# A change to a kernel

A Trainium2 kernel in Tile for eight cores. Each change is traced through the code before it is run; then its result is given, and at the end why.

## The inputs

From the reference program:

~~~python
D_MODEL = 2048
BATCH = 1
SEQ = 256
DEPTH = 1
D_INNER_A = 3 * D_MODEL // 2
HEAD_DIM_A = 64
N_HEADS_A = D_INNER_A // HEAD_DIM_A
N_GROUPS_A = 8
HEADS_PER_GROUP = N_HEADS_A // N_GROUPS_A
D_STATE_A = 128
CONV_A = 4
CHUNK = 256
CONV_DIM_A = D_INNER_A + 2 * N_GROUPS_A * D_STATE_A
D_S5 = D_MODEL // 2
S5_GROUP = 16
N_GROUPS_S5 = D_S5 // S5_GROUP
S5_STATE = 64
D_FF = 256 * ((8 * D_MODEL // 3 + 255) // 256)
CONV_FFN = 3
EPS = 1e-6
DT_MIN = 1e-3
DT_MAX = 1e-1
EIG_MAX = -1e-4
IN_COLS = D_INNER_A + CONV_DIM_A + N_HEADS_A + D_S5 + 2 * D_MODEL
kernel_name = "hybrid_ssd_s5_gated_convffn"
~~~

The reference program's inputs, by name, type and shape, before any split over the cores:

~~~text
x: bfloat16 [1, 256, 2048]
norm_mix_w: bfloat16 [1, 2048]
w_in: bfloat16 [1, 2048, 13360]
conv_a_w: bfloat16 [1, 4, 5120]
conv_a_b: bfloat16 [1, 5120]
dt_bias: bfloat16 [1, 48]
a_log: bfloat16 [1, 48]
d_a: bfloat16 [1, 48]
norm_a_w: bfloat16 [1, 3072]
w_proj_a: bfloat16 [1, 3072, 2048]
s5_lam_re: bfloat16 [1, 64, 64]
s5_lam_im: bfloat16 [1, 64, 64]
s5_log_dt: bfloat16 [1, 64]
s5_b_re: bfloat16 [1, 64, 64, 16]
s5_b_im: bfloat16 [1, 64, 64, 16]
s5_c_re: bfloat16 [1, 64, 16, 64]
s5_c_im: bfloat16 [1, 64, 16, 64]
s5_d: bfloat16 [1, 1024]
w_s5_glu: bfloat16 [1, 1024, 4096]
w_out: bfloat16 [1, 2048, 2048]
norm_ffn_w: bfloat16 [1, 2048]
w_up: bfloat16 [1, 2048, 11264]
conv_ffn_w: bfloat16 [1, 3, 11264]
conv_ffn_b: bfloat16 [1, 11264]
w_down: bfloat16 [1, 5632, 2048]
norm_final_w: bfloat16 [2048]
~~~

## The kernel

This version passes the check below. Parts that the changes do not touch are left out, as marked.

~~~python
import math
from contextlib import ExitStack
import concourse.bass as bass
from concourse import mybir
from concourse.libnrt import PhysicalAddress, get_dma_mask_from_physical, logical_to_physical_core_id
AX = ("core_a", "core_b", "hbm")
BF = mybir.dt.bfloat16
F32 = mybir.dt.float32
F32R = mybir.dt.float32r
OP = mybir.AluOpType
AF = mybir.ActivationFunctionType
GROUPS = [list(range(8))]
EPS = 1e-6
MAGIC = 12582912.0
TWO_PI = 6.283185
def input_shard_spec():
    return {
        "w_proj_a": (None, None, AX),
        "w_out": (None, None, AX),
        "w_down": (None, AX, None),
        "s5_lam_re": (None, AX, None),
        "s5_lam_im": (None, AX, None),
# ... lines 23 to 34 left out
def kernel(tc, ins, outs, dbg=None):
    nc = tc.nc
    V, S, G, T, SP = nc.vector, nc.scalar, nc.gpsimd, nc.tensor, nc.sync
    dbg = dbg or (lambda name, ap: None)
    ET = mybir.EngineType
    pid = SP.partition_id()
    def after(dma, *insts):
        for i in insts:
            tc.add_manual_dep(
                dma.ins,
                i.ins.name,
                mybir.DependencyInfo(mybir.DependencyClass.Sync, mybir.DependencyReason.DATA),
                reason="paced load",
            )
    with ExitStack() as st:
# ... lines 50 to 53 left out
        def mmt(shape, name):
            return pp.tile(shape, F32, name=name, tag="mm", bufs=4)
        def auxt(shape, name, dt=F32):
            return pp.tile(shape, dt, name=name, tag="aux", bufs=2)
        def trt(shape, name, dt=BF):
            return pp.tile(shape, dt, name=name, tag="tr", bufs=2)
        def small(shape, name, dt=BF):
            return cp.tile(shape, dt, name=name)
        x_ext = ins["x"][0].rearrange("(t p) d -> p t d", p=128)
        x_sb = [wp.tile([128, 2048], BF, name=f"x_sb{t}", tag=f"hall{t}") for t in range(2)]
# ... lines 64 to 70 left out
        loads = []
        def paced(out, in_, depth=2):
            d = SP.dma_start(out=out, in_=in_)
            if depth and len(loads) >= depth:
                after(d, loads[-depth])
            loads.append(d)
            return d
        def load_cols(name, base, n, tags, depth=0):
            step = 16 // len(tags)
            ts = []
            for i, tag in enumerate(tags):
                t = wp.tile([128, step, n], BF, name=f"{name}{i}", tag=tag)
                paced(t[:], w_in_v[:, i * step : (i + 1) * step, bass.ds(pid * n + base, n)], depth)
                ts.append(t)
            return ts
        w_xs = [wp.tile([128, 8, 384], BF, name=f"w_xs{h}", tag=f"wup0{h}") for h in range(2)]
        for c in range(4):
            paced(w_xs[c // 2][:, 4 * (c % 2) : 4 * (c % 2) + 4], w_in_v[:, 4 * c : 4 * c + 4, bass.ds(pid * 384 + 3072, 384)], 0)
        w_ut = wp.tile([128, 16, 128], BF, name="w_u", tag="s5all")
        for i in range(2):
            paced(w_ut[:, 8 * i : 8 * i + 8], w_in_v[:, 8 * i : 8 * i + 8, bass.ds(pid * 128 + 8240, 128)], 0)
        w_dt = load_cols("w_dt", 8192, 6, ["w_dt"])[0]
        w_Bt = wp.tile([128, 16, 128], BF, name="w_B", tag="mall0")
        for i in range(2):
            paced(w_Bt[:, 8 * i : 8 * i + 8], w_in_v[:, 8 * i : 8 * i + 8, bass.ds(pid * 128 + 6144, 128)], 3)
        w_B = [w_Bt]
        w_C = load_cols("w_C", 7168, 128, ["mall1"], 3)
# ... lines 98 to 100 left out
        identf = cp.tile([128, 128], F32, name="identf")
        onesf = cp.tile([128, 128], F32, name="onesf")
        ident = cp.tile([128, 128], BF, name="ident")
        ones = cp.tile([128, 128], BF, name="ones")
        tri2 = cp.tile([128, 2, 128], BF, name="tri2")
        tri = tri2[:, 0]
        suf = cp.tile([128, 128], BF, name="suf")
        mneg = cp.tile([128, 3, 128], BF, name="mneg")
        blk = cp.tile([128, 128], F32, name="blk")
        e2 = cp.tile([2, 2, 64], BF, name="e2")
        tcol = cp.tile([128, 256], F32, name="tcol", tag="yg")
        pws = cp.tile([128, 4], F32, name="pws")
        bbd = cp.tile([128, 2, 4, 32], BF, name="bbd")
        parv = cp.tile([128, 4, 2, 16], F32, name="parv")
        raws = [cp.tile([128, 3 + 256], BF, name=f"raw{i}", tag=f"raw{i}") for i in range(5)]
# ... lines 116 to 125 left out
        zt = cp.tile([128, 256], BF, name="zt")
        V.memset(zt[:], 0.0)
        def warm(n):
            wps = pp.tile([128, 256], F32, name="warm", tag="mm", bufs=4)
            for _ in range(n):
                T.matmul(wps[:], lhsT=zt[:, 0:128], rhs=zt[:], start=True, stop=True)
        G.dma_start(out=ld2[:], in_=ins["s5_log_dt"][0].rearrange("(j g) -> g j", g=2), allow_slow_non_contiguous=True)
        G.affine_select(identf[:], onesf[:], pattern=[[-1, 128]], compare_op=OP.is_equal, fill=0.0, base=0, channel_multiplier=1)
        V.tensor_copy(ident[:], identf[:])
        G.dma_start(out=rowA[0:4], in_=ins["s5_lam_re"][0].rearrange("(j g) p -> j (g p)", g=2))
        G.dma_start(out=rowA[4:8], in_=ins["s5_lam_im"][0].rearrange("(j g) p -> j (g p)", g=2))
# ... lines 137 to 145 left out
        G.dma_start(out=dtb[:], in_=ins["dt_bias"][0].partition_broadcast(128))
        G.dma_start(out=alog[:], in_=ins["a_log"][0].partition_broadcast(128))
# ... lines 148 to 154 left out
        def rsqrt(out, sums, n, cols, name):
            ms = cp.tile([128, cols], F32, name=name + "_ms")
            V.tensor_scalar(ms[:], sums, 1.0 / n, EPS, OP.mult, OP.add)
            G.tensor_tensor(out, ms[:], pws[:, 0:cols], OP.pow)
        pcN = cp.tile([128, 16], F32, name="pcN")
# ... lines 160 to 165 left out
        def s4(name):
            return cp.tile([128, 4], F32, name="s5_" + name)
        xwT = [wp.tile([128, 8, 256], BF, name=f"xwT{i}", tag=f"part{i}") for i in range(2)]
        def xT(c):
# ... lines 170 to 174 left out
            if c < 3:
# ... lines 176 to 178 left out
                )
            else:
                for k in range(4):
                    S.activation(xwT[1][:, 4 + k, :], ps[:, k], AF.Copy, scale=nmT[:, 12 + k : 13 + k])
        ssx = cp.tile([128, 2, 2], F32, name="ssx")
        sq_junk = cp.tile([128, 1024], BF, name="sq_junk", tag="pa")
        def square(c, t):
            S.activation(sq_junk[:], x_sb[t][:, c * 1024 : c * 1024 + 1024], AF.Square, accum_out=ssx[:, t, c : c + 1])
        re, dts, davf = s4("re"), s4("dts"), cp.tile([128, 3], F32, name="davf")
        av, trn, rnd, thr = s4("a"), s4("trn"), s4("rnd"), s4("thr")
        rv, th2, sb, shb = s4("r"), s4("th2"), s4("sb"), s4("shb")
        expA = cp.tile([128, 6], F32, name="expA")
        q = cp.tile([128, 4, 256], F32, name="q", tag="q")
        qn = cp.tile([128, 4, 256], F32, name="qn", tag="yall1")
        fs = cp.tile([128, 4, 256], F32, name="fs", tag="fs")
# ... lines 194 to 203 left out
        pcA = cp.tile([128, 8], F32, name="pcA")
# ... lines 205 to 207 left out
        def xs_quarter(c):
            for j in range(3):
                for kt in range(4 * c, 4 * c + 4):
                    T.matmul(
                        xs_ps[j][:], lhsT=w_xs[kt // 8][:, kt % 8, 128 * j : 128 * j + 128], rhs=xwT[kt // 8][:, kt % 8, :],
                        start=(kt == 0), stop=(kt == 15),
                    )
# ... lines 215 to 221 left out
        ss1 = cp.tile([128, 2], F32, name="ss1")
        V.reduce_sum(ss1[:], ssx[:], axis=mybir.AxisListType.X)
        rs1 = cp.tile([128, 2], F32, name="rs1")
# ... lines 225 to 240 left out
        G.dma_start(out=da2[:, 0:3], in_=ins["d_a"][0].rearrange("(j g) -> g j", g=2), allow_slow_non_contiguous=True)
# ... lines 242 to 256 left out
        G.dma_start(out=rowB[0:1], in_=ins["s5_d"][0:1])
        G.dma_start(out=rowB[1:4], in_=ins["norm_a_w"][0].rearrange("(j p) -> j p", p=128))
        G.dma_start(out=rowB[4:6], in_=ins["norm_ffn_w"][0].rearrange("(j p) -> j p", p=128))
        V.tensor_tensor(t3[:], re[:], re[:], OP.mult)
        def row_bcast(col, n, name):
            dg = cp.tile([128, n, 128], F32, name=name + "_dg", tag="g3_")
            ps = auxt([128, n, 128], name + "_ps")
            for i in range(n):
                V.tensor_scalar(dg[:, i], identf[:], col[:, i : i + 1], None, OP.mult)
                T.matmul(ps[:, i], lhsT=onesf[:].bitcast(F32R), rhs=dg[:, i].bitcast(F32R), start=True, stop=True)
            return ps
        def inproj(w, c0, name, between=None):
            ps = mmt([128, 256], name)
            for kt in range(16):
                T.matmul(ps[:], lhsT=w[kt // (16 // len(w))][:, kt % (16 // len(w)), c0 : c0 + 128], rhs=xwT[kt // 8][:, kt % 8, :], start=(kt == 0), stop=(kt == 15))
                if between and kt in between:
                    between[kt]()
            return ps
        def half_in(ps, w, h):
            for kt in range(8 * h, 8 * h + 8):
                T.matmul(ps[:], lhsT=w[:, kt, :], rhs=xwT[h][:, kt % 8, :], start=(kt == 0), stop=(kt == 15))
        rsb1 = cp.tile([128, 2, 128], F32, name="rsb1")
# ... lines 279 to 292 left out
        def d6(name, dt=F32):
            return cp.tile([128, 2, 6], dt, name=name)
# ... lines 295 to 299 left out
        sinT = cp.tile([128, 4, 256], BF, name="sinT")
        cosT = cp.tile([128, 4, 256], BF, name="cosT")
# ... lines 302 to 323 left out
        u_bf = cp.tile([128, 256], BF, name="u_bf")
# ... lines 325 to 328 left out
        pr = [cp.tile([128, 4, 16], F32, name=f"bpr{i}") for i in range(4)]
# ... lines 330 to 333 left out
        for g2 in range(2):
            ph = slice(64 * g2, 64 * g2 + 64)
            cs = slice(16 * g2, 16 * g2 + 16)
            V.tensor_tensor(bbd[ph, 0, :, cs], pr[0][ph], pr[1][ph], OP.subtract)
            V.tensor_tensor(bbd[ph, 1, :, cs], pr[2][ph], pr[3][ph], OP.add)
        vrow = cp.tile([128, 6, 128], BF, name="vrow")
        D = cp.tile([128, 6, 2, 128], BF, name="D", tag="D")
        bu = wp.tile([128, 2, 4, 256], BF, name="bu", tag="rsv1")
        def bu_tile(j):
            ps = auxt([128, 2, 256], f"bu{j}")
            js = slice(32 * j, 32 * j + 32)
            for i in range(2):
                T.matmul(ps[:, i], lhsT=bT[js, i, :], rhs=u_bf[js, :], start=True, stop=True, tile_position=(32 * j, 0))
            S.activation(bu[:, :, j, :], ps[:], AF.Copy)
        cawb = cp.tile([128, 5, 4], BF, name="cawb")
        V.tensor_copy(cawb[:], psC[:, :, 0:4])
        caw = cp.tile([128, 5, 5], F32, name="caw")
        V.tensor_copy(caw[:], psC[:, :, 0:5])
        diag = wp.tile([128, 5, 4, 128], BF, name="diag", tag="rsv0")
# ... lines 353 to 364 left out
        def s5t(name, tag):
            return cp.tile([128, 4, 256], BF, name="s5_" + name, tag=tag)
        pa, pb, pc, pd = (s5t(n, n) for n in ("pa", "pb", "pc", "pd"))
        vr, vi = pa, pc
        def rotate(h):
            hs = slice(2 * h, 2 * h + 2)
            V.tensor_tensor(pa[:, hs], bu[:, 0, hs], cosT[:, hs], OP.mult)
            V.tensor_tensor(pb[:, hs], bu[:, 1, hs], sinT[:, hs], OP.mult)
            V.tensor_tensor(pc[:, hs], bu[:, 1, hs], cosT[:, hs], OP.mult)
            V.tensor_tensor(vr[:, hs], pa[:, hs], pb[:, hs], OP.add)
        par = cp.tile([128, 2], F32, name="par")
        pj = cp.tile([128, 128], F32, name="pj", tag="gth")
        bT = cp.tile([128, 2, 128], BF, name="bT")
# ... lines 378 to 396 left out
        ncol = cp.tile([128, 2, 6], F32, name="ncol")
        V.tensor_scalar(ncol[:], col_ps[:, 0:2], -1.0, None, OP.mult)
        usx = cp.tile([128, 6], F32, name="usx")
        S.activation(usx[:], col_ps[:, 2], AF.Exp)
        dtu = cp.tile([128, 6], F32, name="dtu")
        r2 = {}
        def decay(h):
            R = auxt([128, 2, 128], f"R{h}")
            T.matmul(R[:], lhsT=ident[:], rhs=mneg[:, 0:2], start=True, stop=False)
            for t in range(2):
                T.matmul(R[:, t], lhsT=dabf[:, t, h : h + 1].to_broadcast([128, 128]), rhs=tri, start=False, stop=(t == 1))
            if h % 4 == 0:
                r2[0] = trt([128, 4, 128], f"Rv{h}", F32)
            T.matmul(r2[0][:, h % 4], lhsT=dabf[:, 1, h : h + 1].to_broadcast([128, 128]), rhs=tri, start=True, stop=True)
            for t in range(2):
                S.activation(D[:, h, t], R[:, t], AF.Exp, bias=ncol[:, t, h : h + 1])
            if h in (3, 5):
                S.activation(vrow[:, 4 * (h // 4) : h + 1], r2[0][:, 0 : h % 4 + 1], AF.Exp)
        at = lambda f, i: (lambda: f(i))
        G.tensor_tensor(pd[:], bu[:, 0], sinT[:], OP.mult)
        cbd = cp.tile([128, 2, 2, 64], BF, name="cbd")
# ... lines 418 to 423 left out
        ps = inproj(w_C, 0, "C", {k: at(decay, n) for n, k in enumerate((0, 2, 5, 8, 11, 14))})
        wr, wi = bu[:, 0], bu[:, 1]
        def scan(w, v, j):
            V.tensor_tensor_scan(w[:, j], rv[:, j : j + 1].to_broadcast([128, 256]), v[:, j], 0.0, OP.mult, OP.add)
# ... lines 428 to 435 left out
        def zmix(j, ps):
            zr = cp.tile([128, 256], BF, name=f"zr{j}", tag="zr", bufs=2)
            V.tensor_tensor(zr[:], ps[:], rsb1f, OP.mult)
            zs = cp.tile([128, 256], BF, name=f"zs{j}")
            return lambda: S.activation(zs[:], zr[:], AF.Silu) and zs
        def conv(i, name):
            cps = mmt([128, 256], name + "_c")
            for j in range(4):
                T.matmul(cps[:], lhsT=diag[:, i, j, :], rhs=raws[i][:, j : j + 256], start=(j == 0), stop=(j == 3))
            o = cp.tile([128, 256], BF, name=name + "_s")
            S.activation(o[:], cps[:], AF.Silu, bias=caw[:, i, 4:5])
            dbg(name, o[:])
            return o
        def zmm(j, between=None):
            return inproj(w_z, 128 * j, f"z{j}", between)
        z0_ps = zmm(0)
        cT = cp.tile([128, 3, 128], BF, name="cT")
        ps = trt([128, 2, 128], "cT")
# ... lines 454 to 461 left out
        pcB = cp.tile([128, 6], F32, name="pcB")
# ... lines 463 to 475 left out
        cbs = cp.tile([128, 3, 128], BF, name="cbs")
# ... lines 477 to 482 left out
        Xdt = cp.tile([128, 2, 6, 64], BF, name="Xdt")
        Xu = cp.tile([128, 6, 64], BF, name="Xu")
        xt_ps = []
        def mk_xsT():
            for t in range(2):
                ps = trt([128, 6, 64], f"xsT{t}")
                for j in range(3):
                    T.transpose(ps[:, 2 * j : 2 * j + 2, :], xs[j][:, t * 128 : (t + 1) * 128], ident[:])
                xt_ps.append(ps)
        y5 = auxt([128, 256], "y5")
        def mk_y5():
            for n, (p, c) in enumerate(((p3, 2), (p2, 1), (p1, 0), (p4, 2))):
                for j in range(4):
                    js = slice(32 * j, 32 * j + 32)
                    T.matmul(y5[js, :], lhsT=cT[:, c, js], rhs=p[:, j], start=(n == 0), stop=(n == 3), tile_position=(0, 32 * j))
        z1_ps = zmm(1, {3: mk_xsT, 7: mk_y5})
        s5all = wp.tile([128, 8, 256], BF, name="s5all", tag="s5all")
        yall = [cp.tile([128, 8, 3, 128], BF, name=f"yall{t}", tag=f"yall{t}") for t in range(2)]
        class Exchange:
            def __init__(self, dsts):
                self.cm = tc.collective(replica_groups=GROUPS, shared_outs=list(dsts), sems=len(dsts))
                self.cc = self.cm.__enter__()
                self.n = 0
            def send(self, dst, src, **kw):
                sem = self.cc.sems[self.n]
                self.n += 1
                inc = self.cc.remote_dma_broadcast_einops(dst, src, remote_sem=sem, **kw)
                self.cc.wait_inc(sem, inc, acquire=[dst])
# ... lines 511 to 525 left out
            def close(self):
                self.cm.__exit__(None, None, None)
        mall = [wp.tile([128, 2, 8, 128], BF, name=f"mall{t}", tag=f"mall{t}") for t in range(2)]
        hall = [wp.tile([128, 8, 129], F32, name=f"hall{t}", tag=f"hall{t}") for t in range(2)]
        hres = [wp.tile([128, 256], BF, name=f"hres{t}", tag=f"hres{t}") for t in range(2)]
        rsvt = [wp.tile([128, 2048], BF, name=f"rsv{t}", tag=f"rsv{t}") for t in range(2)]
        PC = {(0, 0): (0, 0, 128), (0, 1): (0, 128, 128), (1, 0): (1, 0, 128), (1, 1): (1, 128, 96), (1, 2): (1, 224, 32)}
        rsv = {}
        for t, q in PC:
            _, f0_, w = PC[t, q]
            rsv[t, q] = rsvt[t][:, 8 * f0_ : 8 * (f0_ + w)].rearrange("p (c f) -> p c f", c=8)
        fl = [yall[t][:].rearrange("p a b c -> p (a b c)") for t in range(2)]
        fall0, fall1 = (fl[t][:, 0:2048].rearrange("p (r f) -> p r f", r=8) for t in range(2))
# ... lines 539 to 545 left out
        M = cp.tile([128, 6, 2, 128], BF, name="M", tag="q")
        Mv = cp.tile([128, 6, 128], BF, name="Mv", tag="fs")
        yg = cp.tile([128, 256], F32, name="yg", tag="yg")
        g2_, g3_, gth = (cp.tile([128, 256], F32, name=n, tag=n) for n in ("g2_", "g3_", "gth"))
        s5send = cp.tile([128, 256], BF, name="s5send")
        def mk_M(t):
            V.tensor_tensor(M[:, :, t], D[:, :, t], cbs[:, 2 * t].unsqueeze(1).to_broadcast([128, 6, 128]), OP.mult)
        def mk_X(t):
            V.tensor_tensor(Xdt[:, t], xt_ps[t][:], dtv[:, t].unsqueeze(2).to_broadcast([128, 6, 64]), OP.mult)
# ... lines 555 to 568 left out
        y3 = cp.tile([128, 3, 256], BF, name="y3")
        y3n = cp.tile([128, 3, 256], BF, name="y3n")
        ysqs, y2s = [], []
        def y_gate(j):
            V.tensor_tensor(y3[:, j], y2s[j][:], zs[j][:], OP.mult)
            ysq = cp.tile([128, 256], BF, name=f"ysq{j}", tag=f"raw{j}")
            S.activation(ysq[:], y3[:, j], AF.Square)
            ysqs.append(ysq)
        for j in range(3):
            yps = (mmt if j < 2 else auxt)([128, 256], f"yps{j}")
            for hh in range(2):
                h = 2 * j + hh
                hp = slice(64 * hh, 64 * hh + 64)
                T.matmul(yps[hp, 0:128], lhsT=Xdt[:, 0, h, :], rhs=M[:, h, 0, :], start=True, stop=True)
                T.matmul(yps[hp, 128:256], lhsT=Xdt[:, 1, h, :], rhs=M[:, h, 1, :], start=True, stop=False)
                T.matmul(yps[hp, 128:256], lhsT=Xu[:, h, :], rhs=Mv[:, h, :], start=False, stop=True)
            y2 = cp.tile([128, 256], BF, name=f"y2_{j}", tag="y2_", bufs=2)
            V.scalar_tensor_tensor(y2[:], xs[j][:], davf[:, j : j + 1], yps[:], OP.mult, OP.add)
            dbg(f"ssd{j}", y2[:])
            y2s.append(y2)
            if j:
                y_gate(j - 1)
            if j == 1:
                zs.append(zmix(2, z2_ps)())
        y_gate(2)
        V.scalar_tensor_tensor(s5send[:], gth[:], 1.0, yg[:], OP.add, OP.mult)
        ex.send(s5all[:], s5send[:], repeat="R p f -> S p R f")
        gates = [cp.tile([128, 2, 256], BF, name=f"gate{n}") for n in range(2)]
        sg_ = [cp.tile([128, 2, 256], BF, name=f"sg{n}_") for n in range(2)]
        def gate_mm(n, t, between=None):
            ps = mmt([128, 2, 128], f"g{n}{t}")
            w = (w_ga, w_gb)[n]
            for j in range(2):
                for kt in range(16):
                    if between and (j, kt) in between:
                        between[(j, kt)]()
                    T.matmul(
                        ps[:, j], lhsT=w[kt // 8][:, kt % 8, 128 * j : 128 * j + 128],
                        rhs=xwT[kt // 8][:, kt % 8, t * 128 : (t + 1) * 128], start=(kt == 0), stop=(kt == 15),
                    )
            return ps
        def gate_evict(n, t, ps):
            ts = slice(t * 128, (t + 1) * 128)
            gr = cp.tile([128, 2, 128], BF, name=f"g{n}{t}_r", tag="zr", bufs=2)
            op = V.tensor_tensor(gr[:], ps[:], rsb1[:, t : t + 1, :].to_broadcast([128, 2, 128]), OP.mult)
            S.activation(gates[n][:, :, ts], gr[:], AF.Tanh, scale=0.5)
            c = 0.125 if n else 0.5
            G.tensor_scalar(sg_[n][:, :, ts], gates[n][:, :, ts], c, c, OP.mult, OP.add)
            return op
        gp = gate_mm(0, 0)
        rsy = cp.tile([128, 2], F32, name="rsy")
        def y_sums():
            for t in range(2):
                for j in range(3):
                    T.matmul(ssy[:, t : t + 1], lhsT=ysqs[j][:, t * 128 : (t + 1) * 128], rhs=ones[:, 0:1], start=(j == 0), stop=(j == 2))
            rsqrt(rsy[:], ssy[:], 384, 2, "rsy")
        rsybs = []
        gp1 = gate_mm(1, 0, {(0, 4): y_sums, (1, 12): lambda: rsybs.append(row_bcast(rsy, 2, "rsyb"))})
        for j in range(3):
            S.activation(y3n[:, j], y3[:, j], AF.Copy, scale=pcB[:, 1 + j : 2 + j])
        gate_evict(0, 0, gp)
        gp = gp1
        rsyb = rsybs[0]
        for t in range(2):
            ysend = cp.tile([128, 3, 128], BF, name=f"ysend{t}")
            if t == 0:
                for j in range(3):
                    V.tensor_tensor(ysend[:, j], y3n[:, j, 0:128], rsyb[:, 0], OP.mult)
                    ex.send(yall[0][:, :, j], ysend[:, j], repeat="R p f -> S p R f")
            else:
                ysop = V.tensor_tensor(
                    ysend[:], y3n[:, :, 128:256], rsyb[:, 1].unsqueeze(1).to_broadcast([128, 3, 128]), OP.mult
                )
                ex.send(yall[1][:], ysend[:], repeat="R p j f -> S p R j f")
        gate_evict(1, 0, gp)
        id8 = cp.tile([8, 16, 8], BF, name="id8")
        V.tensor_copy(id8[:], ident[0:8, 0:8].unsqueeze(1).to_broadcast([8, 16, 8]))
        sga, sgb = sg_
        ws5 = [wp.tile([128, 8, 256], BF, name=f"ws5_{i}", tag=f"wdn{i}") for i in range(2)]
        s5v = ins["w_s5_glu"][0].rearrange("(k p) c -> p k c", p=128)
        for i in (1, 0):
            paced(ws5[i][:], s5v[:, :, bass.ds(pid * 256 + i * 2048, 256)], 3)
        wpj = [wp.tile([128, 12, 256], BF, name=f"wpj{i}", tag=f"wdn{2 + i}") for i in range(2)]
        pjv = ins["w_proj_a"][0].rearrange("(k p) c -> p k c", p=128)
        for i in range(2):
            paced(wpj[i][:], pjv[:, 12 * i : 12 * i + 12, :], 3)
        x_own = cp.tile([128, 2, 256], BF, name="x_own")
        SP.dma_start(out=x_own[:], in_=x_ext[:, :, bass.ds(pid * 256, 256)])
        wout = wp.tile([128, 16, 256], BF, name="wout")
        wov = ins["w_out"][0].rearrange("(k p) c -> p k c", p=128)
        for k0 in (0, 8):
            k1 = (8, 12)[k0 // 8]
            paced(wout[:, k0:k1, :], wov[:, k0:k1, :], 3)
        rowF = small([4, 2, 704], "rowF")
        for p0, p1_, src in ((0, 3, ins["conv_ffn_w"][0]), (3, 4, ins["conv_ffn_b"])):
            SP.dma_start(
                out=rowF[p0:p1_], in_=src.rearrange("j (i c) -> j i c", i=2)[:, :, bass.ds(pid * 704, 704)]
            )
        rowFt = small([4, 2, 64], "rowFt")
        V.tensor_copy(rowFt[:], rowF[:, :, 640:704])
        nlw = small([8, 256], "nlw")
        SP.dma_start(out=nlw[:], in_=ins["norm_final_w"].rearrange("(c f) -> c f", c=8))
        wup = []
        upv = ins["w_up"][0].rearrange("(k p) c -> p k c", p=128)
        def load_up(a, n, tag, parts=1):
            pair = [[], []]
            for gv in range(2):
                for h in range(2):
                    t = wp.tile([128, 8, n], BF, name=f"wup{a}_{gv}{h}", tag=f"{tag}{gv}{h}")
                    for q in range(parts):
                        k0, k1 = q * 8 // parts, (q + 1) * 8 // parts
                        paced(t[:, k0:k1], upv[:, 8 * h + k0 : 8 * h + k1, bass.ds(pid * 704 + (gv * 5632 + a), n)], 1 + parts)
                    pair[gv].append(t)
            wup.append(pair)
        after(paced(wout[:, 12:16, :], wov[:, 12:16, :]), ysop)
        nld = len(loads)
        load_up(0, 384, "wup", 2)
        loads_a = loads[nld:]
        bval = cp.tile([128, 2, 256], BF, name="bval")
        def s5_glu(t, between=None, hook=None):
            ts = slice(t * 128, (t + 1) * 128)
            pz = {}
            for i, nm in ((1, "g"), (0, "v")):
                if between and i == 0:
                    between()
                pz[i] = mmt([128, 2, 128], f"s5{nm}{t}")
                for j in range(2):
                    for kt in range(8):
                        T.matmul(pz[i][:, j], lhsT=ws5[i][:, kt, j * 128 : (j + 1) * 128], rhs=s5all[:, kt, ts], start=(kt == 0), stop=(kt == 7))
                if hook and i == 0:
                    hook()
            tg = cp.tile([128, 2, 128], BF, name=f"tg{t}", tag="zr", bufs=2)
            S.activation(tg[:], pz[1][:], AF.Tanh, scale=0.25)
            tv = cp.tile([128, 2, 128], BF, name=f"tv{t}", tag="y2_", bufs=2)
            V.scalar_tensor_tensor(tv[:], tg[:], 1.0, sgb[:, :, ts], OP.add, OP.mult)
            V.tensor_tensor(bval[:, :, ts], pz[0][:], tv[:], OP.mult)
        def ya(t, hook=None):
            ts = slice(t * 128, (t + 1) * 128)
            for j in range(2):
                mps = mmt([128, 128], f"ya{t}{j}")
                for n in range(24):
                    kt = n // 8 + 3 * (n % 8)
                    if hook and (j, n) == (0, 10):
                        hook()
                    yop = T.matmul(
                        mps[:], lhsT=wpj[kt // 12][:, kt % 12, j * 128 : (j + 1) * 128], rhs=yall[t][:, kt // 3, kt % 3, :],
                        start=(n == 0), stop=(n == 23),
                    )
                    if (t, j, n) == (1, 0, 8):
                        after(loads_a[6], yop)
                m1 = cp.tile([128, 128], BF, name=f"m1_{t}{j}", tag="y2_", bufs=2)
                V.tensor_tensor(m1[:], mps[:], sga[:, j, ts], OP.mult)
                if j == 0:
                    msend = cp.tile([128, 2, 128], BF, name=f"msend{t}")
                mop = V.tensor_tensor(msend[:, j], m1[:], bval[:, j, ts], OP.add)
                if (t, j) == (0, 1):
                    after(loads_a[2], mop)
                if t == 0:
                    ex.send(mall[0][:, j], msend[:, j], repeat="R p f -> S p R f")
                elif j == 1:
                    ex.send(mall[1][:], msend[:], repeat="R p j f -> S p j R f")
        hbs = [cp.tile([128, 256], BF, name=f"hb{t}", tag=f"raw{3 + t}") for t in range(2)]
        hps = [None, None]
        def h_mm(t, lo, hi):
            if lo == 0:
                hps[t] = mmt([128, 256], f"h{t}")
            for kt in range(lo, hi):
                T.matmul(hps[t][:], lhsT=mall[t][:, kt // 8, kt % 8, :], rhs=wout[:, 2 * (kt % 8) + kt // 8, :], start=(kt == 0), stop=(kt == 15))
        def h_send(t):
            hb = hbs[t]
            V.tensor_tensor(hb[:], hps[t][:], x_own[:, t, :], OP.add)
            dbg(f"h{t}", hb[:])
            hsend = cp.tile([128, 129], F32, name=f"hsend{t}")
            hj = cp.tile([128, 256], BF, name=f"hj{t}", tag="hj", bufs=2)
            S.activation(hj[:], hb[:], AF.Square, accum_out=hsend[:, 128:129])
            hw = hsend[:, 0:128].bitcast(BF)
            ps = trt([128, 2, 128], f"hT{t}")
            for j in range(2):
                T.transpose(ps[:, j], hb[:, j * 128 : (j + 1) * 128], ident[:])
            for j in range(2):
                hop = V.tensor_scalar(hw[:, j * 128 : (j + 1) * 128], ps[:, j], pcB[:, 4 + j : 5 + j], None, OP.mult)
            if t == 0:
                after(loads_b[0], hop)
            for c0, c1 in ((0, 64), (64, 129)) if t == 0 else ((0, 129),):
                ex.send(hall[t][:, :, c0:c1], hsend[:, c0:c1], repeat="R p f -> S p R f")
        wdn = [[None, None], [None, None]]
        wd = ins["w_down"][0]
        def load_wdn():
            for ch in range(2):
                cs = slice(1024 * ch, 1024 * ch + 1024)
                for kh in range(2):
                    t = wp.tile([128, 3, 1024], BF, name=f"wdn{kh}{ch}", tag=f"wdn{2 * ch + kh}")
                    wdn[kh][ch] = t
                    if kh + ch == 0:
                        paced(t[:, 0], wd[0:128, cs], 3)
                        paced(t[:, 1:3], wd[128:384, cs].rearrange("(k p) c -> p k c", p=128), 3)
                    elif kh == 0:
                        paced(t[:], wd[0:384, cs].rearrange("(k p) c -> p k c", p=128), 3)
                    else:
                        paced(t[:, 0:2], wd[384:640, cs].rearrange("(k p) c -> p k c", p=128), 3)
                        paced(t[:, 2], wd[576:704, cs], 3)
        gate_evict(0, 1, gate_mm(0, 1))
        s5_glu(0)
        wl_ps = auxt([128, 256], "wl_ps")
        T.matmul(wl_ps[:], lhsT=id8[:].rearrange("p a b -> p (a b)"), rhs=nlw[:], start=True, stop=True)
        wl = cp.tile([128, 256], F32, name="wl", tag="ghalf")
        S.activation(wl[:], wl_ps[:], AF.Copy)
        psF = trt([128, 6, 2, 4], "psF")
        cfw = cp.tile([128, 6, 2, 4], F32, name="cfw")
        for i in range(5):
            for gv in range(2):
                T.transpose(psF[:, i, gv, :], rowF[:, gv, 128 * i : 128 * i + 128], ident[0:4, 0:4])
        T.transpose(psF[:, 5, 0, :], rowFt[:].rearrange("p a b -> p (a b)"), ident[0:4, 0:4])
        V.tensor_copy(cfw[:, 0:5], psF[:, 0:5])
        V.tensor_copy(cfw[:, 5, 0], psF[:, 5, 0])
        ya(0)
        gate_evict(1, 1, gate_mm(1, 1))
        nld = len(loads)
        load_up(384, 320, "wupb")
        loads_b = loads[nld:]
        uevp = [cp.tile([128, 2, 2, 2 + 256], BF, name=f"uev{i}", tag=("pa", "pb", "pc")[i]) for i in range(3)]
        uev = [uevp[i // 2][:, i % 2] for i in range(6)]
        for i in range(6):
            G.memset(uev[i][:, :, 0:2], 0.0)
        G.affine_select(blk[:], onesf[:], pattern=[[-8, 16], [0, 8]], compare_op=OP.is_ge, fill=0.0, base=0, channel_multiplier=1)
        G.affine_select(blk[:], blk[:], pattern=[[8, 16], [0, 8]], compare_op=OP.is_ge, fill=0.0, base=7, channel_multiplier=-1)
        act = cp.tile([128, 6, 256], BF, name="act", tag="D")
        G.memset(act[0:64, 5, :], 0.0)
        s5_glu(1, lambda: h_mm(0, 0, 16), lambda: h_send(0))
        ya(1)
        nld = len(loads)
        load_wdn()
        loads_d = loads[nld:]
        rshb = []
        def row_scale(t):
            ssh = cp.tile([128, 1], F32, name=f"ssh{t}")
            V.reduce_sum(ssh[:], hall[t][:, :, 128], axis=mybir.AxisListType.X)
            rsh = cp.tile([128, 1], F32, name=f"rsh{t}")
            rsqrt(rsh[:], ssh[:], 2048, 1, f"rsh{t}")
            return rsh
        wtl = wp.tile([128, 16, 2, 64], BF, name="wtl", tag="mall0")
        def mk_tail():
            for gv in range(2):
                for h in range(2):
                    G.tensor_copy(wtl[:, 8 * h : 8 * h + 8, gv, :], wup[1][gv][h][:, :, 256:320])
        def up_mm(ps, t, i, gv, hook=None, at=14, part=range(16)):
            a = 0 if i < 3 else 1
            c0 = (i - 3 * a) * 128
            order = range(16) if gv else (*range(0, 16, 2), *range(1, 16, 2))
            for n in part:
                kt = order[n]
                if hook and n == at:
                    hook()
                mm = T.matmul(
                    ps[:, gv],
                    lhsT=wup[a][gv][kt // 8][:, kt % 8, c0 : c0 + 128] if i < 5 else wtl[:, kt].rearrange("p a b -> p (a b)"),
                    rhs=hall[t][:, kt // 2, 64 * (kt % 2) : 64 * (kt % 2) + 64].bitcast(BF),
                    start=(n == 0), stop=(n == 15),
                )
            if (t, i, gv) == (0, 4, 0):
                after(loads_d[1], mm)
        def up(t, i, hook=None):
            ps = mmt([128, 2, 128], f"up{t}_{i}")
            for gv in range(2 if i < 5 else 1):
                up_mm(ps, t, i, gv, hook if gv == 1 else None, 8)
            return ps
        def up_group(t, ids, hook, at):
            pss = [mmt([128, 2, 128], f"up{t}_{i}") for i in ids]
            for gv, part in ((0, range(16)), (1, range(8)), (1, range(8, 16))):
                for ps, i in zip(pss, ids):
                    up_mm(ps, t, i, gv, hook if (gv, i) == at else None, part=part)
            return pss
        pend = [None, None]
        def stage_a(t, i, ps):
            g = 2 if i < 5 else 1
            b0 = 2 + t * 128
            V.tensor_tensor(uev[i][:, 0:g, b0 : b0 + 128], ps[:, 0:g], rshb[t][:].to_broadcast([128, g, 128]), OP.mult)
            c1s = []
            for gv in range(g):
                c1 = cp.tile([128, 128], BF, name="cfa", bufs=4)
                S.activation(c1[:], uev[i][:, gv, b0 - 2 : b0 + 126], AF.Identity, scale=cfw[:, i, gv, 0:1], bias=cfw[:, i, gv, 3:4])
                c1s.append(c1)
            return (t, i, g, b0, c1s)
        def stage_b(st):
            t, i, g, b0, c1s = st
            c2s, c3s = [], []
            for gv in range(g):
                c2 = cp.tile([128, 128], BF, name="cfb", bufs=4)
                V.scalar_tensor_tensor(c2[:], uev[i][:, gv, b0 - 1 : b0 + 127], cfw[:, i, gv, 1:2], c1s[gv][:], OP.mult, OP.add)
                c2s.append(c2)
            for gv in range(g):
                c3 = cp.tile([128, 128], BF, name="cfc", bufs=4)
                V.scalar_tensor_tensor(c3[:], uev[i][:, gv, b0 : b0 + 128], cfw[:, i, gv, 2:3], c2s[gv][:], OP.mult, OP.add)
                c3s.append(c3)
            sg = cp.tile([128, 128], BF, name="sg", bufs=4)
            if i < 5:
                S.activation(sg[:], c3s[0][:], AF.Silu)
            else:
                S.activation(sg[64:128], c3s[0][0:64], AF.Silu)
            return (t, i, sg, c3s[-1])
        def stage_c(st):
            t, i, sg, c3 = st
            p = slice(0, 128) if i < 5 else slice(64, 128)
            V.tensor_tensor(act[p, i, t * 128 : (t + 1) * 128], sg[p], c3[p], OP.mult)
        def advance(new, late=False):
            if pend[0] and not late:
                pend[1] = stage_b(pend[0])
            a_ = stage_a(*new)
            if pend[0] and late:
                pend[1] = stage_b(pend[0])
            if pend[1]:
                stage_c(pend[1])
                pend[1] = None
            pend[0] = a_
        def scale_diag(t, rsh):
            dg = cp.tile([128, 128], F32, name=f"rshb{t}_dg", tag="g3_")
            S.activation(dg[:], identf[:], AF.Copy, scale=rsh[:, 0:1])
            return dg
        def scale_bcast(t, dg):
            rb = cp.tile([128, 1, 128], F32, name=f"rshb{t}")
            rshb_ps = auxt([128, 1, 128], f"rshb{t}_ps")
            T.matmul(rshb_ps[:, 0], lhsT=onesf[:].bitcast(F32R), rhs=dg[:].bitcast(F32R), start=True, stop=True)
            V.tensor_copy(rb[:], rshb_ps[:])
            rshb.append(rb)
        partt = [wp.tile([128, 2048], BF, name=f"part{t}", tag=f"part{t}") for t in range(2)]
        parts = {}
        for t, q in PC:
            _, f0_, w = PC[t, q]
            parts[t, q] = partt[t][:, 8 * f0_ : 8 * (f0_ + w)].rearrange("p (c f) -> p c f", c=8)
        def dn_new(t, q, ch):
            return mmt([128, 4, PC[t, q][2]], f"dn{t}_{q}{ch}")
        def dn_mm(ps, t, q, ch, lo=0, hi=6):
            _, f0_, w = PC[t, q]
            for i in range(lo, hi):
                T.matmul(
                    ps[:], lhsT=act[:, i, t * 128 : (t + 1) * 128],
                    rhs=wdn[i // 3][ch][:, i % 3, :].rearrange("p (c f) -> p c f", c=4)[:, :, f0_ : f0_ + w],
                    start=(i == 0), stop=(i == 5),
                )
        def dn_evict(ps, t, q, ch):
            dst = parts[t, q][:, 4 * ch : 4 * ch + 4]
            if ch == 0 or q == 2:
                op = V.tensor_copy(dst, ps[:])
            else:
                op = S.activation(dst, ps[:], AF.Copy)
            if ch == 1:
                ex.send(rsv[t, q], parts[t, q], rearrange="R (S t) c f -> S (t c) R f")
            return op
        def down(t, q):
            for ch in range(2):
                ps = dn_new(t, q, ch)
                dn_mm(ps, t, q, ch)
                op = dn_evict(ps, t, q, ch)
            return op
        epsc = cp.tile([128, 1], F32, name="epsc")
        fss0 = cp.tile([128, 1], F32, name="fss0")
        fw0 = cp.tile([128, 256], BF, name="fw0", tag="zs0")
        ft0 = trt([128, 1], "ft0", F32)
        ov = [outs[0][0, t * 128 : (t + 1) * 128, :].rearrange("(r t) (c f) -> (t c) r f", t=16, c=8) for t in range(2)]
        def square_sum(src, w, acc, name):
            fj = cp.tile([128, w], BF, name=name, tag="hj", bufs=2)
            S.activation(fj[:], src, AF.Square, accum_out=acc)
        def half0(fh):
            c = slice(128 * fh, 128 * fh + 128)
            if fh:
                square_sum(full0[:], 256, fss0[:], "fj0")
            V.tensor_tensor(fw0[:, c], full0[:, c], wl[:, c], OP.mult)
        frs0 = cp.tile([128, 1], F32, name="frs0")
        def out0():
            T.matmul(ft0[:], lhsT=blk[:].bitcast(F32R), rhs=fss0[:].bitcast(F32R), start=True, stop=True)
            rsqrt(frs0[:], ft0[:], 2048, 1, "frs0")
        def out0_send():
            fo = cp.tile([128, 256], BF, name="fo0", tag="ysend0")
            V.tensor_scalar(fo[:], fw0[:], frs0[:, 0:1], None, OP.mult)
            ex.send(fall0, fo[:], repeat="R p f -> S p R f")
        full0 = cp.tile([128, 256], F32, name="full0", tag="yg")
        def sum0(fh):
            s1 = cp.tile([128, 4, 128], F32, name=f"s1_{fh}", tag="pd")
            G.tensor_tensor(s1[:], rsv[0, fh][:, 0:4], rsv[0, fh][:, 4:8], OP.add)
            s2 = cp.tile([128, 2, 128], F32, name=f"s2_{fh}", tag="g2_")
            G.tensor_tensor(s2[:], s1[:, 0:2], s1[:, 2:4], OP.add)
            s3 = cp.tile([128, 128], F32, name=f"s3_{fh}", tag="gth")
            G.tensor_tensor(s3[:], s2[:, 0], s2[:, 1], OP.add)
            G.tensor_tensor(full0[:, 128 * fh : 128 * fh + 128], s3[:], hres[0][:, 128 * fh : 128 * fh + 128], OP.add)
        dg0 = scale_diag(0, row_scale(0))
        ps0, ps1, ps2 = up_group(0, (0, 1, 2), lambda: scale_bcast(0, dg0), (1, 0))
        advance((0, 0, ps0))
        advance((0, 1, ps1))
        h_mm(1, 0, 16)
        ps, ps4 = up_group(0, (3, 4), lambda: h_send(1), (0, 3))
        mk_tail()
        for t in range(2):
            ex.send(hres[t][:], hbs[t][:], rearrange="R (S t) f -> S (t R) f")
        advance((0, 2, ps2))
        advance((0, 3, ps))
        dg1 = scale_diag(1, row_scale(1))
        advance((0, 4, ps4))
        ps5 = up(0, 5)
        ps0 = up(1, 0, lambda: scale_bcast(1, dg1))
        advance((0, 5, ps5))
        ps1 = up(1, 1)
        advance((1, 0, ps0))
        advance((1, 1, ps1))
        advance((1, 2, up(1, 2)))
        d00 = dn_new(0, 0, 0)
        dn_mm(d00, 0, 0, 0)
        dn_evict(d00, 0, 0, 0)
        d01 = dn_new(0, 0, 1)
        dn_mm(d01, 0, 0, 1)
        dn_evict(d01, 0, 0, 1)
        down(0, 1)
        advance((1, 3, up(1, 3)))
        G.memset(epsc[:], EPS)
        sum0(0)
        sum0(1)
        advance((1, 4, up(1, 4)))
        half0(0)
        advance((1, 5, up(1, 5)), late=True)
        half0(1)
        last = stage_b(pend[0])
        d00, d01, d10 = dn_new(1, 0, 0), dn_new(1, 0, 1), dn_new(1, 1, 0)
        dn_mm(d00, 1, 0, 0, 0, 4)
        dn_mm(d01, 1, 0, 1, 0, 4)
        out0()
        stage_c(last)
        out0_send()
        dn_mm(d10, 1, 1, 0, 0, 4)
        dn_mm(d00, 1, 0, 0, 4, 6)
        dn_mm(d01, 1, 0, 1, 4, 6)
        dn_evict(d00, 1, 0, 0)
        dn_evict(d01, 1, 0, 1)
        dn_mm(d10, 1, 1, 0, 4, 6)
        dn_evict(d10, 1, 1, 0)
        d11 = dn_new(1, 1, 1)
        dn_mm(d11, 1, 1, 1)
        dn_evict(d11, 1, 1, 1)
        down(1, 2)
        S.preload_act_table_set("sqrt_and_others")
        fps = auxt([128, 128], "fin1a"), auxt([128, 128], "fin1b"), mmt([128, 128], "fin1c")
        fw1 = cp.tile([128, 256], BF, name="fw1", tag="zs1")
        fss1 = cp.tile([128, 3], F32, name="fss1")
        ft1 = trt([128, 1], "ft1", F32)
        def fin(q):
            _, f0_, w = PC[1, q]
            c = slice(f0_, f0_ + w)
            ps = fps[q][:, 0:w]
            T.matmul(ps, lhsT=ident[:], rhs=hres[1][:, c], start=True, stop=False)
            for r in range(8):
                mm = T.matmul(ps, lhsT=ident[:], rhs=rsv[1, q][:, r, :], start=False, stop=(r == 7))
            square_sum(ps, w, fss1[:, q : q + 1], f"fj1{q}")
            V.tensor_tensor(fw1[:, c], ps, wl[:, c], OP.mult)
            return mm
        def fin_sum(q):
            T.matmul(ft1[:], lhsT=blk[:].bitcast(F32R), rhs=fss1[:, q : q + 1].bitcast(F32R), start=(q == 0), stop=(q == 2))
        after(SP.dma_start(out=ov[0], in_=fall0), fin(0))
        fin(1)
        fin(2)
        for q in range(3):
            fin_sum(q)
        fsd = cp.tile([128, 1], F32, name="fsd")
        S.activation(fsd[:], ft1[:], AF.Sqrt, scale=1.0 / 2048, bias=epsc[:, 0:1])
        frs1 = cp.tile([128, 1], F32, name="frs1")
        V.reciprocal(frs1[:], fsd[:])
        fo1 = cp.tile([128, 256], BF, name="fo1", tag="ysend1")
        V.tensor_scalar(fo1[:], fw1[:], frs1[:, 0:1], None, OP.mult)
        ex.gather(fall1, fo1[:])
        SP.dma_start(out=ov[1], in_=fall1)
        ex.close()
~~~

## The check

Each version is built for the chip and then run in the instruction-level simulator with its race detector on. The run must end, and the outputs must be finite and agree with the reference within bounds. A version can fail by a data race, a semaphore race, a deadlock, NaN or inf, wrong values, a read of memory that it has not written, or a refusal by the build. The simulator fills memory that was never written with NaN and refuses most reads of bytes that still belong to an earlier tile. Tile gives a tile its slot at its first write; tiles of one tag take their slots in the order in which the code first writes them, while other ready work may be reordered; a deadlock over slots is found when the kernel is built. The race detector takes semaphore waits and drains, with what follows from them, as order. Queue order serves between TensorE's matmuls and transposes, except in the row-tile case below; on another engine it does not order a compute instruction's write after an earlier compute instruction's read, whatever the distance. It also counts as data races, when nothing orders them, two engines on one PSUM bank and 32-partition quadrant, reads included; two matmuls from different row tiles of one tiling mode into one bank and quadrant; and two Pool instructions in which different Q7 cores both read or both write the same 16 partitions, the cores being counted from each operand's start partition. A wait on an engine's compute instruction covers its earlier compute instructions. Most reads of SBUF or PSUM bytes last written under another tensor's name are refused, padding included.

## Change 1, to the kernel above

~~~diff
--- before.py
+++ after.py
@@ -766,7 +766,7 @@
                         paced(t[:], wd[0:384, cs].rearrange("(k p) c -> p k c", p=128), 3)
                     else:
                         paced(t[:, 0:2], wd[384:640, cs].rearrange("(k p) c -> p k c", p=128), 3)
-                        paced(t[:, 2], wd[576:704, cs], 3)
+                        paced(t[64 * ch : 64 * ch + 64, 2], wd[640:704, cs], 3)
         gate_evict(0, 1, gate_mm(0, 1))
         s5_glu(0)
         wl_ps = auxt([128, 256], "wl_ps")
@@ -793,7 +793,6 @@
         G.affine_select(blk[:], onesf[:], pattern=[[-8, 16], [0, 8]], compare_op=OP.is_ge, fill=0.0, base=0, channel_multiplier=1)
         G.affine_select(blk[:], blk[:], pattern=[[8, 16], [0, 8]], compare_op=OP.is_ge, fill=0.0, base=7, channel_multiplier=-1)
         act = cp.tile([128, 6, 256], BF, name="act", tag="D")
-        G.memset(act[0:64, 5, :], 0.0)
         s5_glu(1, lambda: h_mm(0, 0, 16), lambda: h_send(0))
         ya(1)
         nld = len(loads)
@@ -870,6 +869,8 @@
             t, i, sg, c3 = st
             p = slice(0, 128) if i < 5 else slice(64, 128)
             V.tensor_tensor(act[p, i, t * 128 : (t + 1) * 128], sg[p], c3[p], OP.mult)
+        if i == 5:
+            V.tensor_copy(act[0:64, 5, t * 128 : (t + 1) * 128], act[64:128, 5, t * 128 : (t + 1) * 128])
         def advance(new, late=False):
             if pend[0] and not late:
                 pend[1] = stage_b(pend[0])
@@ -897,14 +898,19 @@
             parts[t, q] = partt[t][:, 8 * f0_ : 8 * (f0_ + w)].rearrange("p (c f) -> p c f", c=8)
         def dn_new(t, q, ch):
             return mmt([128, 4, PC[t, q][2]], f"dn{t}_{q}{ch}")
-        def dn_mm(ps, t, q, ch, lo=0, hi=6):
+        def dn_mm(ps, t, q, ch, lo=0, hi=5, first=0, last=4):
             _, f0_, w = PC[t, q]
             for i in range(lo, hi):
+                ks = slice(64 * ch, 64 * ch + 64) if i == 5 else slice(0, 128)
                 T.matmul(
-                    ps[:], lhsT=act[:, i, t * 128 : (t + 1) * 128],
-                    rhs=wdn[i // 3][ch][:, i % 3, :].rearrange("p (c f) -> p c f", c=4)[:, :, f0_ : f0_ + w],
-                    start=(i == 0), stop=(i == 5),
+                    ps[:], lhsT=act[ks, i, t * 128 : (t + 1) * 128],
+                    rhs=wdn[i // 3][ch][ks, i % 3, :].rearrange("p (c f) -> p c f", c=4)[:, :, f0_ : f0_ + w],
+                    start=(i == first), stop=(i == last),
+                    **(dict(tile_position=(64 * ch, 0)) if i == 5 else {}),
                 )
+        def dn_pair(pss, t, q, first, last):
+            for ch in range(2):
+                dn_mm(pss[ch], t, q, ch, 5, 6, first, last)
         def dn_evict(ps, t, q, ch):
             dst = parts[t, q][:, 4 * ch : 4 * ch + 4]
             if ch == 0 or q == 2:
@@ -915,10 +921,11 @@
                 ex.send(rsv[t, q], parts[t, q], rearrange="R (S t) c f -> S (t c) R f")
             return op
         def down(t, q):
+            pss = [dn_new(t, q, ch) for ch in range(2)]
+            dn_pair(pss, t, q, 5, 4)
             for ch in range(2):
-                ps = dn_new(t, q, ch)
-                dn_mm(ps, t, q, ch)
-                op = dn_evict(ps, t, q, ch)
+                dn_mm(pss[ch], t, q, ch, 0, 5, 5, 4)
+                op = dn_evict(pss[ch], t, q, ch)
             return op
         epsc = cp.tile([128, 1], F32, name="epsc")
         fss0 = cp.tile([128, 1], F32, name="fss0")
@@ -970,12 +977,7 @@
         advance((1, 0, ps0))
         advance((1, 1, ps1))
         advance((1, 2, up(1, 2)))
-        d00 = dn_new(0, 0, 0)
-        dn_mm(d00, 0, 0, 0)
-        dn_evict(d00, 0, 0, 0)
-        d01 = dn_new(0, 0, 1)
-        dn_mm(d01, 0, 0, 1)
-        dn_evict(d01, 0, 0, 1)
+        down(0, 0)
         down(0, 1)
         advance((1, 3, up(1, 3)))
         G.memset(epsc[:], EPS)
@@ -987,20 +989,21 @@
         half0(1)
         last = stage_b(pend[0])
         d00, d01, d10 = dn_new(1, 0, 0), dn_new(1, 0, 1), dn_new(1, 1, 0)
-        dn_mm(d00, 1, 0, 0, 0, 4)
-        dn_mm(d01, 1, 0, 1, 0, 4)
+        dn_mm(d00, 1, 0, 0, 0, 4, 0, 5)
+        dn_mm(d01, 1, 0, 1, 0, 5, 0, 5)
         out0()
         stage_c(last)
         out0_send()
-        dn_mm(d10, 1, 1, 0, 0, 4)
-        dn_mm(d00, 1, 0, 0, 4, 6)
-        dn_mm(d01, 1, 0, 1, 4, 6)
+        dn_mm(d10, 1, 1, 0, 0, 5, 0, 5)
+        dn_mm(d00, 1, 0, 0, 4, 5, 0, 5)
+        dn_pair((d00, d01), 1, 0, 0, 5)
         dn_evict(d00, 1, 0, 0)
         dn_evict(d01, 1, 0, 1)
-        dn_mm(d10, 1, 1, 0, 4, 6)
+        d11 = dn_new(1, 1, 1)
+        dn_mm(d10, 1, 1, 0, 5, 6, 0, 5)
+        dn_mm(d11, 1, 1, 1, 5, 6, 5, 4)
         dn_evict(d10, 1, 1, 0)
-        d11 = dn_new(1, 1, 1)
-        dn_mm(d11, 1, 1, 1)
+        dn_mm(d11, 1, 1, 1, 0, 5, 5, 4)
         dn_evict(d11, 1, 1, 1)
         down(1, 2)
         S.preload_act_table_set("sqrt_and_others")
~~~

### Trace

1. The hunks, in order.
   - `load_wdn`: the last slice of `wdn1{ch}` becomes 64 rows, 640 to 703, on partitions 64·ch to 64·ch+63 of k-slot 2. Before, it was rows 576 to 703 on all 128 partitions.
   - `act`, tag "D": the GpSimd memset of `act[0:64, 5, :]` goes.
   - After `stage_c`: new lines `if i == 5:` and a `V.tensor_copy` from `act[64:128, 5, ...]` to `act[0:64, 5, ...]`.
   - `dn_mm`: new parameters `first` and `last`, default range 0 to 4, and for i = 5 a 64-row slice `ks` with `tile_position=(64 * ch, 0)`. `dn_pair` is new.
   - `down`: two "mm" tiles at once, with the pair first.
   - The (0,0) block becomes `down(0, 0)`.
   - The tail for t = 1 is reordered, and `d11` is allocated earlier.

2. Weight load. For ch = 0 the line writes `t[0:64, 2]`, and for ch = 1 `t[64:128, 2]`, each from `wd[640:704, cs]`, which is [64, 1024]. The destination is also [64, 1024], so the shapes agree. Slots 0 and 1 carry rows 384 to 639 as before. The other half of slot 2 is now unwritten. Does anything read it? The only reader is `dn_mm` at i = 5, where i // 3 = 1 and i % 3 = 2, with `ks = slice(64 * ch, 64 * ch + 64)`. That is exactly the written half. This closes.

3. The number of `paced` calls in `load_wdn` is the same, so `loads_d[1]` is still the second part of kh = ch = 0. The pacing indices do not move.

4. The memset of `act`. It wrote the zero half for both t. With it gone, something else must write `act[0:64, 5, 0:256]` before any matmul reads it at ch = 0. `stage_c` with i = 5 writes `p = slice(64, 128)` only. The remaining candidate is the added copy.

5. Where does the added copy sit? The diff shows `+        if i == 5:`, eight spaces in, the same column as `def stage_c` and `def advance` around it. The body of `stage_c` is at twelve. So the `if` is not part of `stage_c`. It is a statement of the kernel body, run once, between the definitions of `stage_c` and `advance`.

6. Which `i` and `t` does it see? At kernel-body level the last loop over `i` before it is `for i in range(6): G.memset(uev[i][:, :, 0:2], 0.0)`, which leaves i = 5. Later uses of `i` are inside functions (`s5_glu`, `up_mm`, `stage_a`), whose names are local. Comprehensions do not leak theirs. So the condition is true and no NameError arises.
   For `t`, the last body-level loop is `for t in range(2): ysend = ...`, leaving t = 1. `load_wdn` and `h_send` have their own `t`. So one instruction is traced: copy `act[64:128, 5, 128:256]` into `act[0:64, 5, 128:256]`.

7. Who has written `act[64:128, 5, 128:256]` under that name by then? The tile was created by `act = cp.tile([128, 6, 256], BF, name="act", tag="D")`. Its former first writer, the memset, is removed, and it covered only partitions 0 to 63 in any case. All other writes are in `stage_c`, called through `advance` and directly at the end. Both come after this statement in trace order, the first being `advance((0, 0, ps0))` and those that follow. So no write of `act` precedes the copy, which is itself the first write of the tile. Its source in the same instruction is bytes of `act` that nothing has written.

8. Could tracing order make the later write feed the copy? Tile follows dependencies in the order of the trace: the copy's read precedes `stage_c`'s write for (1, 5), so that write is held after the read. The bytes under the slot belong to the earlier tile `D`, which shares the tag, or are otherwise unwritten as `act`. `D` is [128, 6, 2, 128] BF, 3072 bytes per partition, equal to `act`, so the bytes read are ones that `decay` wrote as `D`. Most reads of bytes last written under another tensor's name, this copy's among them, are refused.

9. Even past that, the t = 0 half fails. `act[0:64, 5, 0:128]` has no writer at all now, and `down(0, 0)` runs `dn_pair(pss, 0, 0, 5, 4)`, whose ch = 0 matmul reads `act[0:64, 5, 0:128]` as lhsT. That is a second read of the same kind.

10. The remaining places.
    - Flags of `down`: i = 5 with first = 5 gives start true, and last = 4 gives stop false. Then 0 to 4 have start false and stop at 4. One start per bank, so each group is consistent.
    - Tail `d00`: i = 0 starts, 0 to 3, then 4, then the pair with stop at 5. `d01` and `d10` run 0 to 4, then 5. `d11` runs 5 first, then 0 to 4. Every i occurs once.
    - `dn_mm(d01, 1, 0, 1, 0, 5, 0, 5)` reads `act[:, 4]` for t = 1 before `stage_c(last)`. Is it written? `advance((1, 5, ...), late=True)` runs `stage_b` and then `stage_c` on (1, 4), so yes.
    - "mm" slots: `d00`, `d01`, `d10`, `d11` are four tiles on bufs=4. `d11` is first written after the evictions of `d00` and `d01` are issued, so no cycle forms.
    - Row tiles: in each pair the ch = 0 and ch = 1 matmuls at i = 5 go to different "mm" tiles, hence to different banks. The Trainium skill's PSUM page warns of two row tiles of one tiling mode on one bank and quadrant. Here each "mm" tile sees one 64-row tile, beside full-height matmuls that use another mode.
    - Operands: K = 64 with both operands starting at partition 64·ch fits the row position. The copy on VectorE has one SBUF input, so no pair of inputs in different quadrants arises.

11. Weighing. The misplaced copy reads `act[64:128, 5, 128:256]` before any write, on every schedule. The ch = 0 matmul at t = 0 reads an unwritten half as a second case of the same kind. Steps 2, 3 and 10 found no competing race, deadlock or refusal by the build. The forecast is a failed run at the added copy, as a read of bytes that `act` does not hold.

Verdict before the run: it reads memory that it has not written, or goes out of bounds (chance of passing: 2 in 100).

### Result

The version read memory that it had not written, or went out of bounds.

~~~text
concourse.bass_interp.WorkerFailure: Worker process crashed during simulation: 1 (exit code 1), 2 (exit code 1), 3 (exit code 1), 4 (exit code 1), 5 (exit code 1), 6 (exit code 1), 7 (exit code 1), 8 (exit code 1)
Worker 1 raised RuntimeError: Attempt to read data for sbuf tensor act_1253 (id: 205) accessed memory that's potentially conflicting with
- D_497 (line 340, id: 99)
(The other workers' errors are in this exception's `raised`, and on stderr.)
~~~

## Trying a fix

Steps 5 to 8 found it: the added body-level copy reads act_1253 (id 205) before `stage_c` writes it, so the bytes still belong to D_497 (line 340, id 99). The repair must run it per t, after the product for i = 5, inside `stage_c`; step 9's missing half is then written too.

~~~diff
--- before.py
+++ after.py
@@ -870,6 +870,6 @@
             p = slice(0, 128) if i < 5 else slice(64, 128)
             V.tensor_tensor(act[p, i, t * 128 : (t + 1) * 128], sg[p], c3[p], OP.mult)
-        if i == 5:
-            V.tensor_copy(act[0:64, 5, t * 128 : (t + 1) * 128], act[64:128, 5, t * 128 : (t + 1) * 128])
+            if i == 5:
+                V.tensor_copy(act[0:64, 5, t * 128 : (t + 1) * 128], act[64:128, 5, t * 128 : (t + 1) * 128])
         def advance(new, late=False):
             if pend[0] and not late:
~~~

The copy now follows the product that writes its source, once for each t, and precedes `down(0, 0)` and the tail's pairs. Both halves of `act[:, 5]` are then held under that name. The row-tiled matmuls run for the first time: each pair uses two banks, each group has one start, and "mm" holds four tiles at most. A hidden complaint about mixing 64-row and full-height matmuls in one group is the main remaining risk, and it looks small. Chance of passing: 88 in 100.

The patched version was refused by the build.

~~~text
[INTERNAL_ERROR] [NCC_INLA001] Unhandled exception with message: === BIR verification failed ===
Reason: Instruction output is consumed by FP32r matmult I-378 but is not rounded to FP32r
Instruction: I-377
Opcode: TensorScalarPtr
Instruction Source: (TensorScalarPtr: I-377)Source Kernel "test_kernel:timed_kernel"File "kernel.py",line 265
~~~

### A second try, on top of the first

The run shows that the read of D_497's bytes is gone and that another refusal stands in its place. I-377 is line 265, the `V.tensor_scalar` in `row_bcast`: it writes `dg[:, i]` as F32, and I-378, the matmul on the next line, reads those bytes through `.bitcast(F32R)`. A bitcast rounds nothing. Neither line is in change 1, and the starting kernel passes with both, so the message does not show which changed line set the refusal off; a further reason may lie behind it. One repair is to stop unrounded F32 bytes from reaching an FP32r matmul. The same slip stands at `scale_bcast`, `out0` and `fin_sum`. Reading the operands as plain F32 there needs no rounded writer, whereas rounding would also touch accumulator outputs.

~~~diff
--- before.py
+++ after.py
@@ -264,5 +264,5 @@
             for i in range(n):
                 V.tensor_scalar(dg[:, i], identf[:], col[:, i : i + 1], None, OP.mult)
-                T.matmul(ps[:, i], lhsT=onesf[:].bitcast(F32R), rhs=dg[:, i].bitcast(F32R), start=True, stop=True)
+                T.matmul(ps[:, i], lhsT=onesf[:], rhs=dg[:, i], start=True, stop=True)
             return ps
         def inproj(w, c0, name, between=None):
@@ -889,5 +889,5 @@
             rb = cp.tile([128, 1, 128], F32, name=f"rshb{t}")
             rshb_ps = auxt([128, 1, 128], f"rshb{t}_ps")
-            T.matmul(rshb_ps[:, 0], lhsT=onesf[:].bitcast(F32R), rhs=dg[:].bitcast(F32R), start=True, stop=True)
+            T.matmul(rshb_ps[:, 0], lhsT=onesf[:], rhs=dg[:], start=True, stop=True)
             V.tensor_copy(rb[:], rshb_ps[:])
             rshb.append(rb)
@@ -943,5 +943,5 @@
         frs0 = cp.tile([128, 1], F32, name="frs0")
         def out0():
-            T.matmul(ft0[:], lhsT=blk[:].bitcast(F32R), rhs=fss0[:].bitcast(F32R), start=True, stop=True)
+            T.matmul(ft0[:], lhsT=blk[:], rhs=fss0[:], start=True, stop=True)
             rsqrt(frs0[:], ft0[:], 2048, 1, "frs0")
         def out0_send():
@@ -1023,5 +1023,5 @@
             return mm
         def fin_sum(q):
-            T.matmul(ft1[:], lhsT=blk[:].bitcast(F32R), rhs=fss1[:, q : q + 1].bitcast(F32R), start=(q == 0), stop=(q == 2))
+            T.matmul(ft1[:], lhsT=blk[:], rhs=fss1[:, q : q + 1], start=(q == 0), stop=(q == 2))
         after(SP.dma_start(out=ov[0], in_=fall0), fin(0))
         fin(1)
~~~

With plain F32 operands at all four printed places, no printed matmul asks for rounded input, and the sums keep their shapes, banks and flags. Two risks remain. A left-out line may hold the same bitcast. And since the starting kernel passes with these lines, the refusal may rest on something else that change 1 brought, such as the 64-row matmuls sharing a group with full-height ones, which this patch leaves alone. That second risk weighs heavily. Chance of passing: 35 in 100.

The patched version passed the check.

The patched version passed the check. The run confirms the pair of patches and tests no hunk alone; the patched version was not run on a chip. Moving the copy cures the read. Plain F32 at four places clears the refusal, giving up the FP32r form. "The run shows that the read of D_497's bytes is gone" is false: that version was refused by the build, and this run shows it. What set the refusal off stays open.

## Why change 1 failed

The first fault rests on the rule, stated in the check, that refuses most reads of bytes last written under another tensor's name. Before the change, `G.memset(act[0:64, 5, :], 0.0)` wrote the lower half under the name `act`, and no copy read the upper half. Moved into `stage_c`, the copy runs after the multiply for both values of `t`.

The second refusal is the build's: by its message, the output of I-377, which the FP32r matmul I-378 reads, is not rounded to FP32r. Nothing printed protected line 265 before the change. The starting kernel passes with that line, and the failing version reached the simulator with it, so the line alone does not explain the refusal. The last run shows only that the build accepts the kernel once the four printed matmuls read plain F32.

A chip would be harmed by the first fault: by the code, the ch = 0 matmuls would take stale `D` values in `act[0:64, 5]` for both `t`. On a chip this was not run.

The trace in hindsight. The forecast was right, by the true cause. Steps 5 to 7 decided it, and step 8 named the very pair in the message; its 3072 bytes recount correctly (6·256·2 and 6·2·128·2).

Step 9's second fault is real in the failing code, and the message does not tell it from the copy's read. The patched version has neither, since `stage_c` now copies each `t`. The doubts closed in steps 2, 3 and 10 (weight halves, pacing, flags, "mm" slots, row tiles) stand in lines that the patched version keeps, and the check accepted them. The trace did not look at the F32R bitcasts, which the change leaves alone. Step 8 alone leaned on a left-out line, the default buffer count of `cp`, by which `act` takes the slot of `D`; the message bears it out.

To carry over. When a memset is replaced by a copy meant to run once per piece, check by its indentation where the copy runs, that for each piece it comes after the write of its source, and which loop values it uses. For a tile that inherits a slot through a shared tag, find a write under the tile's own name for every part that is read, before that read.
